# A change to a kernel

A Trainium2 kernel in raw Bass. Each change is traced through the code before it is run; then its result is given, and at the end why.

## The inputs

From the reference program:

~~~python
D_MODEL = 1024
BATCH = 1
SEQ = 512
DEPTH = 2
HEAD_DIM = 64
MIX_WIDTH = D_MODEL
A_HEADS = 4
DIFF_QK_DIM = HEAD_DIM // 2
DIFF_V_DIM = HEAD_DIM
B_HEADS = 6
C_HEADS = 6
DILATED_PATTERNS = ((128, 1), (512, 4), (2048, 16))
Q_BLOCK = 128
ROPE_THETA = 10000.0
D_FF = 2816
CONV_WIDTH = 3
NORM_EPS = 1e-6
SUBLN_EPS = 1e-5
FORGET_BIAS_INIT = 4.0
A_Q = A_HEADS * 2 * DIFF_QK_DIM
A_K = A_HEADS * 2 * DIFF_QK_DIM
A_V = A_HEADS * DIFF_V_DIM
B_W = B_HEADS * HEAD_DIM
C_W = C_HEADS * HEAD_DIM
IN_COLS = A_Q + A_K + A_V + 3 * B_W + 3 * C_W + C_HEADS
DEPTH_2 = 1
CHUNK = 64
N_MEM = 256
D_MIX = D_MODEL
D_RNN = D_MIX // 2
D_ATT = D_MIX - D_RNN
N_RNN_BLOCKS = 8
RNN_BLOCK = D_RNN // N_RNN_BLOCKS
CONV_WIDTH_2 = 4
RG_LRU_C = 8.0
N_ATT_HEADS = 8
ATT_HEAD_DIM = D_ATT // N_ATT_HEADS
LEFT_CHUNKS = 8
BAND = (LEFT_CHUNKS + 1) * CHUNK
REL_CLIP = 128
N_XHEADS = 4
XHEAD_DIM = D_MODEL // N_XHEADS
N_GROUPS = 4
EXPERTS_PER_GROUP = 8
N_EXPERTS = N_GROUPS * EXPERTS_PER_GROUP
def setup_inputs(seed=0):
    out = dict(first_inputs(seed))
    for name, value in second_inputs(seed + 1).items():
        if name != "x":
            out[name + "_2"] = value
    return out
def setup_inputs(seed=0):
    import zlib
    import numpy as np
    out = dict(_drawn_inputs(seed))
    spreads = {}
    factors = {'g_attn': 3.802,
     'subln_g': 3.404,
     'g_mlp': 3.593,
     'conv_b': 3.867,
     'rnn_ba_2': 8.0,
     'rnn_bx_2': 4.858,
     'gn_att_w_2': 3.18,
     'ln2_w_2': 8.0,
     'mem_norm_w_2': 8.0,
     'router_group_b_2': 64.0,
     'router_expert_b_2': 38.352,
     'final_norm_w_2': 7.772,
     'ln3_w_2': 8.0}
    for name, (base, spread) in spreads.items():
        noise = np.random.default_rng([zlib.crc32(name.encode()), seed]).standard_normal(out[name].shape)
        drawn = base * np.exp(spread * noise) if base else spread * noise
        out[name] = jnp.asarray(drawn.astype(out[name].dtype))
    for name, factor in factors.items():
        out[name] = (out[name] * factor).astype(out[name].dtype)
    return out
~~~

## The kernel

This version passes the check below. Parts that the changes do not touch are left out, as marked.

~~~python
import math
from contextlib import ExitStack
import numpy as np
import concourse.bass as bass
from concourse import mybir
P = 128
T = 512
NT = T // P
D = 1024
KD = D // P
DEPTH = 2
HD = 64
A_HEADS, B_HEADS, C_HEADS = 4, 6, 6
# ... lines 14 to 29 left out
GROUPS, PER_GROUP = 4, 8
EXPERTS = GROUPS * PER_GROUP
D_EXP = 512
NR = GROUPS + EXPERTS
BLK = 128
SUB = 64
OVER = 8
BLOCKS = EXPERTS + OVER
PAD_ROW = 4096
TURN = (0, 1, 2, None, 3, 4, None, 5, 6, 7)
TURNS = len(TURN)
SPARE = {q: n for n, q in enumerate(q for q in range(TURNS) if TURN[q] is None)}
# ... lines 42 to 49 left out
SLOTS2 = IN2 + OUT2 + 16
# ... lines 51 to 85 left out
K_ID, K_ON, K_OD, K_OR, K_BO, K_RA, K_RB, K_TRI = (6 * T + P * i for i in range(8))
K_SEL = K_TRI + P
K_TOK = K_SEL + C_HEADS * P
SEL_LO, SEL_TWO = 32, 64
SEL_ROWS = SEL_LO + C_HEADS
K_EI = K_TOK + NT
K_BB = K_EI + EXPERTS
K_BASE = K_BB + OVER
# ... lines 94 to 98 left out
AX = mybir.AxisListType
# ... lines 100 to 127 left out
def build(nc, a):
    with ExitStack() as ctx:
# ... lines 130 to 136 left out
        hT, arena, S, tmp, kc = [sb(n, shape) for n, shape in shared.items()]
# ... lines 138 to 152 left out
        ident, ones, onesD = kc[:, K_ID:K_ID + P], kc[:, K_ON:K_ON + P], kc[:, K_OD:K_OD + P]
        onesR, blk64 = kc[:, K_OR:K_OR + P], kc[:, K_BO:K_BO + P]
        toep = sb("toep", [P, 2, T])
        sq = tmp[:, 0:2 * T].rearrange("p (b t) -> p b t", b=2)
        hn = tmp[:, 2 * T:4 * T].rearrange("p (b t) -> p b t", b=2)
        raw, t1 = sq, hn
# ... lines 159 to 164 left out
        std = sb("std", [P, T])
        rs = sb("rs", [P, T])
# ... lines 167 to 185 left out
        rt = sb("rt", [P, 6, NT, EXPERTS])
# ... lines 187 to 189 left out
        rsm = sb("rsm", [P, 12, NT])
        e32 = sb("e32", [P, 6, EXPERTS])
        i32 = sb("i32", [P, 2, EXPERTS], I32)
        slot_i = sb("slot_i", [P, 2, 2, NT], I32)
        slot_f = sb("slot_f", [P, 2, 2, NT])
        token = sb("token", [P, 2, NT])
        src_c = sb("src_c", [P, BLOCKS], I32)
        src_y = sb("src_y", [P, BLOCKS], I32)
        blkE = sb("blkE", [P, OVER], I32)
        blkU = sb("blkU", [P, OVER], I32)
        blkM = sb("blkM", [P, EXPERTS], I32)
        psum = ctx.enter_context(nc.psum_tensor("bank", [P, 8, 512], F32))
        bank = [psum[:, i, :] for i in range(8)]
# ... lines 203 to 215 left out
        xv = big[:, 12 * T:16 * T].rearrange("p (m c) -> p m c", m=2)
        o2 = v[:, :, T:2 * T]
        a_rec, g_rec = o2, qk[:, 4:8, :]
# ... lines 219 to 225 stand in the diff
              gpad[:, :, :].rearrange("p a t -> p (a t)")[:, 0:D], wgate[:, :, :, :].rearrange("p m c n -> p (m c n)")]
        XS = len(xs)
        xsT = xT[:, 4:8, :].rearrange("p (b k) (j c) -> p b (k j) c", b=2, c=P)
# ... lines 229 to 233 left out
        zero_rows = arena[:, 24576:24576 + D]
        last_is = toep[:, 0, :].rearrange("p (t c) -> p t c", t=NT)
        last_part = toep[:, 1, :].rearrange("p (t c) -> p t c", t=NT)
        last_of = toep[:, 1, :]
        last_bank = ((4, 6, 0, 2), (5, 7, 1, 3))
        last_x = [psum[:, last_bank[0][t]:last_bank[1][t] + 1, :].rearrange("p b c -> p (b c)") for t in range(2)]
        token_std, token_scale = small[:, 40:44], small[:, 44:48]
        y_got_t = ering[:, 3:5, :].rearrange("p r (i c) -> p (r i) c", c=D)
        fw = kc[:, 0:D]
# ... lines 243 to 249 stand in the diff
            mem_turned mem_ready conv2_ready gate_in gate_done gates_ready rec_in rec_a rec_t rec_u rec_s rec_g rec_ready router_in
            logits_out h_tok_ready h_tok_out x_tok_turned x_tok_ready logits_done group_shifted second_shifted
            sel_exp sel_ready count_done slots_in rows_found src_made
            plan_ready xe_in0 xe_in1 xe_in2 xe_in3 xe_in4 xe_turned xeT_ready w_e0 w_e1 w_e2 w_e3 w_e4 w_e5 w_o0 w_o1 w_o2
# ... lines 254 to 285 left out
        def slot_read(eng, l, i):
            if HALVES[i]:
                eng.wait_ge(s["tiles_done"], tiles(l, CUM[i + 1]))
# ... lines 289 to 307 left out
        def tiles(l, n):
            return l * TILES + TILES + n
        block = ctx.enter_context(nc.Block())
        @block.sync
        def _(sp):
# ... lines 313 to 341 left out
                    sp.wait_ge(s["tiles_done"], base(TILES, CUM[j + 1]))
# ... lines 343 to 392 left out
                        sp.wait_ge(s["tiles_done"], tiles(l, 2))
# ... lines 394 to 416 left out
            sp.wait_ge(s["setup_ready"], 1)
# ... lines 418 to 424 left out
            sp.wait_ge(s["tiles_done"], tiles(DEPTH - 1, CUM[SLOTS - DOWN_SLOTS]))
            sp.dma_start(mem_tok, a["mem_2"].rearrange("b (m p) d -> p (b m) d", p=P)).then_inc(s["mem_in"], 16)
            i = 0
            for name, n in (("w_in_2", IN2), ("xk_w_2", 4), ("w_out_2", OUT2), ("xv_w_2", 4), ("xq_w_2", 4), ("xo_w_2", 4)):
                w = a[name][0].rearrange("(k p) n -> p k n", p=P)
                for c in range(n):
                    if i < PROJ_RING:
                        slot_free(DEPTH, i)
                    else:
                        sp.wait_ge(s["tiles_done"], tiles(DEPTH, 2 * (i - PROJ_RING) + 2))
# ... lines 435 to 437 left out
            def load_part(e, slot, m, told):
                w = ew[m][bass.ds(e, 1)].rearrange("e (p k) n -> p (e k) n", k=KD if m < 2 else 4)
                dst = ering[:, 3 * (1 - slot) + m, :].rearrange("p (k n) -> p k n", k=w.shape[1])
                sp.dma_start(dst, w).then_inc(s[told], 16)
            def load_turn(g, q, parts):
# ... lines 443 to 452 left out
                else:
                    e, slot = g * 8 + TURN[q], TURN[q] % 2
                    was = q - 1
                    while TURN[was] is None or TURN[was] % 2 != slot:
                        if TURN[was] is None and TURN[was - 1] % 2 == slot:
                            break
                        was -= 1
                    for m in parts:
                        for half in range(2):
                            sp.wait_ge(s[f"in{half}_done" if m < 2 else f"down{half}_done"], g * TURNS + (was + 1))
                        load_part(e, slot, m, f"w_e{3 * slot + m}")
# ... lines 464 to 474 stand in the diff
                    load_turn(g, q - 1, (2,))
            for q in range(3, TURNS - 1):
                load_turn(BLOCKS // TURNS - 1, q, (0, 1))
# ... lines 478 to 489 left out
        def _(pe):
            mm = nc.tensor.matmul
            pe.sem_inc(s["tiles_done"], TILES)
# ... lines 493 to 499 left out
            for k in range(KD):
                b = bank[4 + k % 2]
                if k >= 2:
                    pe.wait_ge(s["x_updated"], k - 1)
                for t in range(NT):
                    ins = nc.tensor.transpose(b[:, t * P:(t + 1) * P], x_rows[:, t, k * P:(k + 1) * P], ident)
                ins.then_inc(s["x_turned"], 1)
            def keep_busy(b, n, width=T):
                for _ in range(n):
                    mm(b[:, 0:width], onesD, one6[:, 0:width], start=True, stop=True)
# ... lines 510 to 513 left out
            def mod_fold(done, sums, b):
# ... lines 515 to 517 left out
                ins.then_inc(s["mod_turned"], 1)
# ... lines 519 to 524 left out
            def norm_chunk(n, k, b=7):
                pe.wait_ge(s["sq_ready"], n * KD + k + 1)
                mm(bank[b][:, :], onesD, sq[:, k % 2, :], start=k == 0, stop=k == KD - 1).then_inc(s["sq_used"], 1)
            def norm_summed(n):
                pe.wait_ge(s["sq_used"], n * KD + SUMMED)
# ... lines 530 to 559 left out
                            ins.then_inc(s["tiles_done"], 1)
# ... lines 561 to 705 left out
                            half(bank[h % 2], i, j, normed_lo, lambda: [early(l, n) for n in early_slots(h, 0)]).then_inc(s["tiles_done"], 1)
# ... lines 707 to 750 left out
                    ins.then_inc(s["tiles_done"], 1)
# ... lines 752 to 756 left out
                    proj_half(bank[d % 2], i, j, normed_lo).then_inc(s["tiles_done"], 1)
# ... lines 758 to 783 left out
                                ins.then_inc(s["tiles_done"], 1)
# ... lines 785 to 800 left out
                                ins.then_inc(s["tiles_done"], 1)
# ... lines 802 to 830 left out
                    half(bank[h % 2], i, j, normed_lo).then_inc(s["tiles_done"], 1)
# ... lines 832 to 867 left out
                mem_feature(bank[h % 2], XK_AT + h // 2, h % 2).then_inc(s["tiles_done"], 1)
# ... lines 869 to 887 left out
                        proj_half(bank[d % 2], i, j, lo).then_inc(s["tiles_done"], 1)
# ... lines 889 to 896 left out
            def arrived(k):
                pe.wait_ge(s["h_ready"], 5 * KD + (k + 1))
# ... lines 899 to 902 left out
            pe.wait_ge(s["x_updated"], 72)
            for h in range(8):
# ... lines 905 to 908 left out
                mem_token(bank[h % 2], XV_AT + h // 2, h % 2).then_inc(s["tiles_done"], 1)
            i = XQ_AT
            for h in range(8):
# ... lines 912 to 914 left out
                if h == 0:
                    def arrived(k):
                        pe.wait_ge(s["h_ready"], 6 * KD + (k + 1))
                        pe.wait_ge(s["h_lo_ready"], 6 * KD + (k + 1))
                    proj_pair(i, normed_lo, arrived)
                elif h >= 2:
                    proj_half(bank[h % 2], i + h // 2, h % 2, normed_lo).then_inc(s["tiles_done"], 1)
# ... lines 922 to 956 left out
            for t in range(NT):
                ins = nc.tensor.transpose(bank[6][:, t * P:(t + 1) * P], rs[:, t * P:(t + 1) * P], ident)
            ins.then_inc(s["logits_done"], 1)
            keep_busy(bank[1], 7)
            pe.wait_ge(s["sel_ready"], 1)
            for t in range(NT - 1):
# ... lines 963 to 976 stand in the diff
            def turn_rows(i, n, b0=4):
                pe.wait_ge(s[f"xe_in{i}"], n * 16 + 16)
                for k in range(KD):
# ... lines 980 to 1008 left out
            def expert_in(g, q, first=False):
                g, q = g + q // TURNS, q % TURNS
                b, par = g * TURNS + q, q % 2
                if TURN[q] is None:
                    o, slot = g * len(SPARE) + SPARE[q], TURN[q - 1] % 2
# ... lines 1014 to 1028 left out
                else:
                    e, slot = g * 8 + TURN[q], TURN[q] % 2
# ... lines 1031 to 1034 left out
                    for m in range(2):
                        pe.wait_ge(s[f"w_e{3 * slot + m}"], g * 64 + (16 * (TURN[q] // 2) + 16))
                    gate_up(par, slot, 0)
                    second_half(more, gate_up, par, slot, "in1_done")
            def expert_out(g, q, first=False):
                g, q = g + q // TURNS, q % TURNS
                b, par = g * TURNS + q, q % 2
                if TURN[q] is None:
                    o, slot = g * len(SPARE) + SPARE[q], TURN[q - 1] % 2
# ... lines 1044 to 1056 left out
                else:
                    e, slot = g * 8 + TURN[q], TURN[q] % 2
# ... lines 1059 to 1063 left out
                    pe.wait_ge(s[f"w_e{3 * slot + 2}"], g * 64 + (16 * (TURN[q] // 2) + 16))
                    down(par, slot, 0)
                    second_half(more, down, par, slot, "down1_done")
            def expert_turn(g, q, first=False, last=False):
# ... lines 1068 to 1078 left out
                if TURN[(q + 1) % TURNS] is not None:
                    turn_rows((q + 1) % XS, g * (TURNS // XS) + (q + 1) // XS)
                expert_out(g, q - 1, first)
            turn_rows(0, 0)
# ... lines 1083 to 1091 stand in the diff
                    expert_turn(g, q)
            for q in range(2, TURNS):
# ... lines 1094 to 1100 stand in the diff
            def last_rows(t, c):
                for half in range(2):
                    pe.wait_ge(s[f"y{half}_ready"], 2 * (BLOCKS - 1) + c + 1)
                mm(bank[last_bank[c][t]][:, :], last_of[:, t * P:(t + 1) * P], ysb[:, 1, c * T:(c + 1) * T], start=t >= 2, stop=True).then_inc(s["tiles_done"], 1)
# ... lines 1105 to 1114 left out
        def _(act):
            af = nc.scalar.activation
            act.wait_ge(s["setup_ready"], 1)
# ... lines 1118 to 1120 left out
            def norm_sum(n, before, b=7, also=None):
                for k in range(KD):
                    if also is not None:
                        also(k)
                    act.wait_ge(s["x_updated"], before + (k + 1))
                    if k >= 2:
                        act.wait_ge(s["sq_used"], n * KD + (k - 1))
                    af(sq[:, k % 2, :], xT[:, k, :], ACT.Square).then_inc(s["sq_ready"], 1)
                act.wait_ge(s["sq_used"], n * KD + KD)
                af(std[:, :], bank[b][:, :], ACT.Sqrt, bias=epsc[:, 0:1]).then_inc(s["std_ready"], 1)
            def norm_shift(n, shift):
                for k in range(KD):
                    act.wait_ge(s["hn_ready"], n * KD + (k + 1))
                    af(hT_r[:, k, :], hn[:, k % 2, :], ACT.Identity, bias=pc[:, shift + k:shift + k + 1]).then_inc(s["h_ready"], 1)
            def norm_hi(k, hn0):
                act.wait_ge(s["hn_ready"], hn0 + (k + 1))
                af(hT_r[:, k, :], hn[:, k % 2, :], ACT.Copy).then_inc(s["h_ready"], 1)
            def attention(jobs, U, N, J, out, after=None, tail=None):
# ... lines 1139 to 1141 left out
                for j in range(n + LAG + 1):
# ... lines 1143 to 1150 left out
                    if LAG <= j < n + LAG:
                        jj = j - LAG
                        w = (jobs[jj][3] + 1) * P
                        for tile in range(tile0[jj], tile0[jj + 1]):
# ... lines 1155 to 1157 left out
                            af(turned(tile)[:, 0:w], bank[4 + tile % 2][:, 0:w], ACT.Copy).then_inc(s["pt_ready"], 1)
                    if j >= LAG + 2 and last_of_pair(jobs[j - LAG - 2]):
                        pair = jobs[j - LAG - 2][2] // 2
                        act.wait_ge(s["pv_done"], J + (j - LAG - 1))
                        af(out(pair), bank[6 + pair % 2][:, :], ACT.Copy).then_inc(s["o_copied"], 1)
# ... lines 1163 to 1166 left out
                af(out(pair), bank[6 + pair % 2][:, :], ACT.Copy).then_inc(s["o_copied"], 1)
# ... lines 1168 to 1192 left out
                    act.wait_ge(s["tiles_done"], tiles(l, CUM[j + 1]))
                elif HALVES[j]:
                    act.wait_ge(s["tiles_done"], l * TILES + CUM[j + 1])
# ... lines 1196 to 1202 left out
                    act.wait_ge(s["tiles_done"], tiles(DEPTH, 2 * (i - 1)))
                elif HALVES[SLOTS - 2 + i]:
                    act.wait_ge(s["tiles_done"], DEPTH * TILES + CUM[SLOTS - 1 + i])
# ... lines 1206 to 1239 left out
                    act.wait_ge(s["tiles_done"], tiles(l, h + 1))
# ... lines 1241 to 1292 left out
                    act.wait_ge(s["tiles_done"], l * TILES + (TILES + CUM[IN_SLOTS + OUT_SLOTS + n] + 2))
# ... lines 1294 to 1331 left out
            for h in range(2 * IN2):
                if h >= 16:
                    act.wait_ge(s["tiles_done"], tiles(L, h + 1))
# ... lines 1335 to 1337 left out
                    c, t0 = (h - h % 2 - 16) * P, 2 * (h % 2)
# ... lines 1339 to 1384 left out
                act.wait_ge(s["tiles_done"], tiles(L, 2 * XK_AT + h + 1))
# ... lines 1386 to 1415 left out
                act.wait_ge(s["tiles_done"], tiles(L, 2 * XV_AT + h + 1))
# ... lines 1417 to 1423 left out
                act.wait_ge(s["tiles_done"], tiles(L, 2 * XQ_AT + h + 1))
# ... lines 1425 to 1429 left out
            for j in range(n + 4):
# ... lines 1431 to 1436 left out
                if 2 <= j < n + 2:
# ... lines 1438 to 1442 left out
                    af(PTx[:, g % 2, 0:2, qb * P:(qb + 1) * P], bank[4 + jj % 2][:, 0:2 * P].rearrange("p (k q) -> p k q", q=P), ACT.Copy).then_inc(s["pt_ready"], 1)
                if j >= 4 and (j - 4) % NT == NT - 1:
                    g = (j - 4) // NT
                    act.wait_ge(s["pv_done"], G + g + 1)
                    for dt in range(2):
                        af(hT_r[:, 2 * g + dt, :], bank[6 + dt][:, :], ACT.Copy).then_inc(s["o_copied"], 1)
            def x_tok_copy(k):
                act.wait_ge(s["x_tok_turned"], k + 1)
                for pair in range(2):
                    af(xtok_pairs[pair][:, :, k * P:(k + 1) * P], bank[2 + k % 2][:, 2 * pair * P:2 * (pair + 1) * P].rearrange("p (t c) -> p t c", t=2),
                       ACT.Copy).then_inc(s["x_tok_ready"], 1)
            for k in range(KD):
# ... lines 1455 to 1458 left out
                act.wait_ge(s["x_updated"], 72 + k + 1)
                if k >= 2:
                    act.wait_ge(s["sq_used"], 8 * KD + (k - 1))
                af(sq[:, k % 2, :], xT[:, k, :], ACT.Square).then_inc(s["sq_ready"], 1)
# ... lines 1463 to 1465 left out
            af(rs[SUB:P, :], bank[7][SUB:P, :], ACT.Copy).then_inc(s["logits_out"], 1)
            act.wait_ge(s["logits_done"], 2)
            af(token_std, bank[6][:, SUB:SUB + 3 * P + 1:P], ACT.Sqrt, bias=epsc[:, 0:1]).then_inc(s["std_ready"], 1)
            x_tok_copy(KD - 1)
            act.wait_ge(s["x_tok_ready"], 2 * KD)
            act.wait_ge(s["rs_ready"], DEPTH + 3)
            for t in range(NT):
                af(x_rows[:, t, :], xtok[t], ACT.Copy, scale=token_scale[:, t:t + 1]).then_inc(s["h_tok_ready"], 1)
                act.wait_ge(s["h_tok_ready"], t + 1)
                act.dma_start(h_dram[t * P:(t + 1) * P, :], x_rows[:, t, :]).then_inc(s["h_tok_out"], 16)
# ... lines 1476 to 1478 left out
            af(rsm[:, 4, :], rsm[:, 4, :], ACT.Exp).then_inc(s["sel_exp"], 1)
            act.dma_start(fw, bass.AP(a["final_norm_w_2"].tensor, 0, [[0, P], [1, D]])).then_inc(s["fw_in"], 16)
            def expert_silu(b, first=False):
                for half, gate0 in enumerate((SUB, 0)):
# ... lines 1483 to 1485 left out
                    af(eg[half * SUB:(half + 1) * SUB, :], bank[half][gate0:gate0 + SUB, :], ACT.Silu).then_inc(s["silu_e"], 1)
            def copy_act(b):
                act.wait_ge(s["actT_turned"], b + 1)
                af(eaT, bank[6][:, :].rearrange("p (k c) -> p k c", k=4), ACT.Copy).then_inc(s["actT_ready"], 1)
            def copy_out(b, par, sent):
                if sent is not None:
                    act.wait_ge(s[f"y_out{par}"], sent)
                act.wait_ge(s["down0_done"], b + 1)
                for c in range(2):
# ... lines 1495 to 1502 stand in the diff
            expert_silu(2)
            copy_act(1)
            copy_out(1, 1, None)
# ... lines 1506 to 1516 left out
            for c in range(2):
                for half in range(2):
                    act.wait_ge(s[f"down{half}_done"], BLOCKS)
                    af(ysb[half * SUB:(half + 1) * SUB, 1, c * T:(c + 1) * T], bank[2 + half][c * SUB:(c + 1) * SUB, :], ACT.Copy).then_inc(s[f"y{half}_ready"], 1)
            af(small[:, 36:37], epsc[:, 0:1], ACT.Sqrt)
            for t in range(NT):
                if t < 2:
                    act.wait_ge(s["tiles_done"], tiles(DEPTH, 2 * SLOTS2) + 2 * t + 2)
# ... lines 1525 to 1530 left out
        def _(dve):
            vec = nc.vector
            base = [0, 0]
            def link(ins):
                base[1] += 1
                ins.then_inc(s["chain"], 1)
                dve.wait_ge(s["chain"], base[0] + base[1])
            def stt(out, in0, sc, in1, op0, op1):
                return vec.scalar_tensor_tensor(out=out, in0=in0, scalar=sc, in1=in1, op0=op0, op1=op1)
            def log_sigmoid_terms(z, e, t, out, announce, wait_exp):
                stt(e, z, -1.0, z, ALU.mult, ALU.max).then_inc(announce, 1)
# ... lines 1542 to 1565 left out
            vec.memset(small[:, :], 0.0).then_inc(s["setup_ready"], 1)
            dve.wait_ge(s["setup_ready"], 1)
# ... lines 1568 to 1575 left out
            vec.tensor_scalar(pc2[:, E_ROOT:E_ROOT + KD], pc2[:, E_ROOT:E_ROOT + KD], EPS2, None, ALU.add).then_inc(s["fin_gain"], 1)
# ... lines 1577 to 1579 left out
                vec.tensor_copy(xT[:, k, :], bank[4 + k % 2][:, :]).then_inc(s["x_updated"], 1)
# ... lines 1581 to 1604 left out
                    vec.tensor_tensor(rs[:, :], sq[:, 0, :], sq[:, 1, :], ALU.add).then_inc(s["sq_used"], 2)
                elif k > 1:
                    dve.wait_ge(s["sq_used"], n * KD + k)
                    vec.tensor_tensor(rs[:, :], rs[:, :], sq[:, k % 2, :], ALU.add).then_inc(s["sq_used"], 1)
# ... lines 1609 to 1752 left out
            with dve.Fori(0, DEPTH) as l:
                base[0], base[1] = l * CH_LAYER + CH0, 0
                with dve.If(l > 0):
                    proj_rest(l, 0)
                    dve.wait_ge(s["x_updated"], l * 24 + KD)
                    vec.tensor_copy(pc[:, :].rearrange("p (o c) -> p o c", o=1), pcall[:, bass.ds(l, 1), :])
                    dve.wait_ge(s["std_ready"], 2 * l + 1)
                    vec.reciprocal(rs[:, :], std[:, :]).then_inc(s["rs_ready"], 1)
                dve.wait_ge(s["rs_ready"], l + 1)
# ... lines 1762 to 1765 left out
                vec.tensor_tensor(wfz_r[:, 1, :, :], wfz[:, :, :], wfz_r[:, 0, :, :], ALU.subtract).then_inc(s["fz_lo"], 1)
# ... lines 1767 to 1769 left out
                for h in range(2 * IN_SLOTS):
                    if h in ROPE:
# ... lines 1772 to 1784 left out
                        vec.tensor_tensor(qk[:, QK_OF[h], :], t1[:, r % 2, :], rot[:, r % 2, :], ALU.add).then_inc(s["rope_done"], 1)
# ... lines 1786 to 1799 left out
                for t in range(2):
                    dve.wait_ge(s["sub_root"], l * 2 + (t + 1))
                    stt(sub_dev(t), hT[:, t, :], pc[:, C_SUB:C_SUB + 1], sub_dev(t), ALU.mult, ALU.mult).then_inc(s["sub_done"], 1)
                for t in range(2):
                    dve.wait_ge(s["sub_hi"], l * 2 + (t + 1))
                    vec.tensor_tensor(h_lo[:, t, :], sub_dev(t), hT_r[:, t, :], ALU.subtract).then_inc(s["sub_lo"], 1)
                proj_rest(l, IN_SLOTS + 1)
                for d in range(KD):
                    dve.wait_ge(s["tiles_done"], tiles(l, CUM[IN_SLOTS] + d + 1))
# ... lines 1809 to 1813 left out
                    if d == 6:
                        split_lo(l, 0)
                norm(2 * l + 1, C_GM, pc, SH2)
# ... lines 1817 to 1823 stand in the diff
                    hh, f = divmod(n, UP_SLOTS + DOWN_SLOTS)
                    if f < UP_SLOTS:
                        f += hh * FH
# ... lines 1827 to 1832 left out
                        stt(y[:, f % 2, :], gpad[:, f % 2, 0:T], col(0), y[:, f % 2, :], ALU.mult, ALU.add).then_inc(s["conv_done"], 1)
# ... lines 1834 to 1852 left out
            for k in range(KD):
                dve.wait_ge(s["h_ready"], 4 * KD + (k + 1))
                if k == KD // 2:
                    dve.wait_ge(s["mem_turned"], KD)
                stt(h_lo[:, k, :], xT[:, k, :], pc2[:, E_LN1 + k:E_LN1 + k + 1], hT_r[:, k, :], ALU.mult, ALU.subtract).then_inc(s["h_lo_ready"], 1)
# ... lines 1858 to 1861 left out
            dve.wait_ge(s["std_ready"], 2 * L + 1)
            vec.reciprocal(late_scale, std[:, :]).then_inc(s["rs_ready"], 1)
            dve.wait_ge(s["rs_ready"], DEPTH + 1)
            def take(h):
                dve.wait_ge(s["tiles_done"], tiles(L, h + 1))
# ... lines 1867 to 1884 left out
            def rec_root(c):
# ... lines 1886 to 1888 left out
                stt(r_gate[c], h_rec[c % 2], 2.0, r_gate[c], ALU.mult, ALU.mult).then_inc(s["rec_u"], 1)
# ... lines 1890 to 1902 left out
                    vec.tensor_tensor(total, parts[0] if k == 1 else total, parts[k], ALU.add).then_inc(s["sq_used"], 1)
# ... lines 1904 to 1911 left out
            vec.tensor_copy(token_rs, bank[6][:, 0:3 * P + 1:P]).then_inc(s["rs_ready"], 1)
# ... lines 1913 to 1967 left out
            def group_scaled(grp):
                src, g = ((xc, E_GR), (o2, E_GA))[grp]
                for k in range(CT):
                    stt(S[:, k, :], src[:, k, :], pc2[:, g + k:g + k + 1], rs[:, :], ALU.mult, ALU.mult).then_inc(s["g_ready"], 1)
            def group_rest(grp):
                for k in range(CT):
                    at = CT * grp + k
                    dve.wait_ge(s["h_ready"], 5 * KD + (at + 1))
                    vec.tensor_tensor(h_lo[:, at, :], S[:, k, :], hT_r[:, at, :], ALU.subtract).then_inc(s["h_lo_ready"], 1)
            dve.wait_ge(s["std_ready"], 7)
# ... lines 1978 to 1984 left out
            dve.wait_ge(s["std_ready"], 8)
# ... lines 1986 to 1992 left out
            def to_x(i, beside=None):
                for d in range(KD):
                    dve.wait_ge(s["tiles_done"], tiles(L, 2 * i + d + 1))
# ... lines 1996 to 2008 left out
            dve.wait_ge(s["x_updated"], 64)
# ... lines 2010 to 2035 left out
            dve.wait_ge(s["router_in"], 48)
            vec.memset(wrt_pad[:, KD * NR:(KD - 1) * NR + SUB], 0.0)
# ... lines 2038 to 2043 stand in the diff
            dve.wait_ge(s["std_ready"], 10)
            vec.reciprocal(token_scale, token_std).then_inc(s["rs_ready"], 1)
            dve.wait_ge(s["rs_ready"], DEPTH + 3)
            tt = vec.tensor_tensor
            for t in range(NT):
                ins = stt(rlog[:, t, :], bank[6][:, t * P:t * P + NR], token_scale[:, t:t + 1], rb[:, :], ALU.mult, ALU.add)
# ... lines 2050 to 2060 left out
            tt(rg4[:, 0, :, :], glog, rsm[:, 0, :].unsqueeze(2).to_broadcast([P, NT, GROUPS]), ALU.subtract).then_inc(s["group_shifted"], 1)
            link(vec.tensor_scalar(rg4[:, 2, :, :], rg4[:, 2, :, :], 1.0, -NEG, ALU.subtract, ALU.mult))
            el = rt[:, 0, :, :]
            for t in range(NT):
                ins = tt(el[:, t, :].rearrange("p (g e) -> p g e", g=GROUPS), rlog[:, t, GROUPS:NR].rearrange("p (g e) -> p g e", g=GROUPS),
                         rg4[:, 2, t, :].unsqueeze(2).to_broadcast([P, GROUPS, PER_GROUP]), ALU.add)
            link(ins)
            first_max(el, EXPERTS, rsm[:, 1, :], rt[:, 1, :, :], rt[:, 2, :, :])
            link(stt(el, rt[:, 2, :, :], 3.0 * NEG, el, ALU.mult, ALU.add))
# ... lines 2070 to 2080 stand in the diff
            link(vec.tensor_scalar(i32[:, 1, :], i32[:, 0, :], shift, shift, ALU.arith_shift_right, ALU.logical_shift_left))
            link(vec.tensor_copy(e32[:, 1, :], i32[:, 1, :]))
            link(vec.tensor_tensor_scan(e32[:, 2, :], one6[:, 0:EXPERTS], e32[:, 1, :], 0.0, ALU.mult, ALU.add))
            base_of = kc[:, K_BASE:K_BASE + EXPERTS]
# ... lines 2085 to 2126 stand in the diff
                    for half in range(2):
                        dve.wait_ge(s[f"in{half}_done"], b - 1)
                for k in (0, 4):
                    gain = gcol[:, k:k + 4].unsqueeze(2).to_broadcast([P, 4, P])
                    ins = tt(xsT[:, par, k:k + 4, :], bank[b0 + k // 4][:, :].rearrange("p (k c) -> p k c", k=4), gain, ALU.mult)
                ins.then_inc(s["xeT_ready"], 1)
            def expert_act(b, first=False):
                if not first:
                    dve.wait_ge(s["actT_turned"], b)
                for half in range(2):
                    at = slice(half * SUB, (half + 1) * SUB)
                    dve.wait_ge(s["silu_e"], b * 2 + (half + 1))
                    tt(ea[at, :], eg[at, :], bank[half][at, :], ALU.mult).then_inc(s["act_e"], 1)
            def expert_copy(b, par, sent):
                if sent is not None:
                    dve.wait_ge(s[f"y_out{par}"], sent)
                dve.wait_ge(s["down1_done"], b + 1)
                for c in range(2):
# ... lines 2145 to 2150 stand in the diff
            link(vec.tensor_scalar(rsm[:, 6, :], rsm[:, 4, :], 1.0, None, ALU.add))
            link(tt(rsm[:, 6, :], rsm[:, 6, :], rsm[:, 5, :], ALU.mult))
            link(vec.reciprocal(rsm[:, 7, :], rsm[:, 6, :]))
            link(tt(rsm[:, 8, :], rsm[:, 7, :], rsm[:, 4, :], ALU.mult))
            link(vec.tensor_scalar(slot_f[:, 0, :, :], slot, -float(BLK * COLUMN[BLOCKS - 1]), None, ALU.add))
            for j, part in enumerate((last_is, last_part)):
                for t in range(NT):
                    ins = vec.tensor_scalar(part[:, t, :], row_ids, slot_f[:, 0, j, t:t + 1], rsm[:, 7 + j, t:t + 1], ALU.is_equal, ALU.mult)
# ... lines 2159 to 2164 stand in the diff
            expert_act(2)
            expert_rows(3, 1)
            expert_copy(1, 1, None)
# ... lines 2168 to 2184 left out
            def last_add(t):
                for c in range(2):
                    dve.wait_ge(s["tiles_done"], tiles(DEPTH, 2 * SLOTS2) + 2 * t + c + 1)
                    ins = tt(xtok[t][:, c * T:(c + 1) * T], xtok[t][:, c * T:(c + 1) * T], bank[last_bank[c][t]][:, :], ALU.add)
                ins.then_inc(s["y_used"], 1)
            def scaled(t):
                dve.wait_ge(s["fin_std"], t + 1)
                link(vec.reciprocal(small[:, 36 + t:37 + t], small[:, 36 + t:37 + t]))
                stt(xtok[t], last_x[t] if t < 2 else xtok[t], small[:, 36 + t:37 + t], fw, ALU.mult, ALU.mult).then_inc(s["out_ready"], 1)
# ... lines 2194 to 2200 left out
        def _(pool):
            pool.wait_ge(s["plan_ready"], 1)
            pool.wait_ge(s["h_tok_out"], 16 * NT)
            pool.wait_ge(s["x_tok_turned"], KD)
            def take_rows(b):
                if b >= XS:
                    pool.wait_ge(s["xe_turned"], b - XS + 1)
                pool.indirect_dma_start(xs[b % XS], None, h_dram, bass.IndirectOffsetOnAxis(src_c[:, COLUMN[b]:COLUMN[b] + 1], 0),
                                        bounds_check=T - 1, oob_is_err=False).then_inc(s[f"xe_in{b % XS}"], 16)
            def give_rows(b):
                for half in range(2):
# ... lines 2212 to 2222 stand in the diff
                give_rows(b)
def constants():
    k = np.zeros((P, NK), np.float32)
    p, pos = np.arange(P), np.arange(T, dtype=np.float32)
    for at_c, at_s, at_r, dim in ((K_CA, K_SA, K_RA, HD // 2), (K_CB, K_SB, K_RB, HD)):
        inv = (1.0 / (np.float32(10000.0) ** (np.arange(0, dim, 2, dtype=np.float32) / np.float32(dim)))).astype(np.float32)
        ang = inv[(p % dim) % (dim // 2)][:, None] * pos[None, :]
# ... lines 2230 to 2287 left out
~~~

## The check

Each version is built for the chip and then run in the instruction-level simulator with its race detector on. The run must end, and the outputs must be finite and agree with the reference within bounds. A version can fail by a data race, a semaphore race, a deadlock, NaN or inf, wrong values, a read of memory that it has not written, or a refusal by the build. The simulator fills memory that was never written with NaN and refuses most reads of bytes that still belong to an earlier tile.

## Change 1, to the kernel above

~~~diff
--- before.py
+++ after.py
@@ -219,7 +219,12 @@
         squares = [sq[:, 0, :], sq[:, 1, :], rot[:, 0, :], rot[:, 1, :]]
         o_lo = [kc_r[:, d * T:(d + 1) * T] if d < 6 else arena_r[:, 22528 + d * T:22528 + (d + 1) * T] for d in range(KD)]
         row_is = wgate[:, :, :, :]
-        block_is = toep[:, 1, 0:2 * NT * BLOCKS].rearrange("p (j t b) -> p j t b", j=2, t=NT)
+        place_of = toep[:, 1, :].rearrange("p (j t b) -> p j t b", j=2, t=NT)
+        row_spare = sq[:, :, :].rearrange("p j (t c) -> p j t c", t=NT)
+        spare_is = std[:, 64:128].rearrange("p (j t b) -> p j t b", j=2, t=NT)
+        place_spare = std[:, 256:384].rearrange("p (j t b) -> p j t b", j=2, t=NT)
+        rank_of = std[:, 400:408].rearrange("p (j t) -> p j t", j=2)
+        pad_cols = std[:, 416:480]
         row_ids, block_ids = kc[:, K_RA:K_RA + P], kc[:, K_RB:K_RB + BLOCKS]
         ering = arena[:, 0:24576].rearrange("p (r c) -> p r c", r=6)
         xs = [xT[:, 0:2, :].rearrange("p k t -> p (k t)"), xT[:, 2:4, :].rearrange("p k t -> p (k t)"), kc[:, D:2 * D],
@@ -243,7 +248,7 @@
         names = """consts_in tables_in mod_copied x_in rows_in small_in w6_in mod_in0 mod_in1 mod_in2 mod_in3 mod_in4 mod_in5 mod_in6 mod_in7
             mod_rest0 mod_rest1
             w_in0 w_in1 w_in2 w_in3 w_in4 rows_turned cols_copied silu_c lam_exp lam2 sub_root mod_used
-            next_added mod_turned x_turned x_updated setup_ready rs_ready fin_gain fin_root sq_ready sq_used std_ready hn_ready h_ready
+            last_turned mod_turned x_turned x_updated setup_ready rs_ready fin_gain fin_root sq_ready sq_used std_ready hn_ready h_ready
             tiles_done down_done acc_copied rot_done rope_done fz_done z_ready z_abs z_exp decay_ready chain s_done
             max_ready exp_done p_ready t_done pt_ready pv_done o_copied sub_sq sub_sum sub_std sub_done
             hi_ready lo_ready h_lo_ready o_low sub_hi sub_lo fz_hi fz_lo g_ready gated_hi gated_lo_ready gpad_ready conv_done silu_done act_ready toep_in0 toep_in1 toep_in2 toep_in3 mem_in mem_sq mem_std mem_scaled
@@ -464,11 +469,14 @@
             sp.wait_ge(s["o_copied"], DEPTH * PAIRS + HEADS2 // 2 + 2 * XHEADS)
             for m in range(3):
                 load_part(0, 0, m, f"w_e{m}")
+            sp.wait_ge(s["tiles_done"], tiles(DEPTH, 2 * (SLOTS2 - 1)))
+            load_part(1, 1, 0, "w_e3")
             sp.wait_ge(s["tiles_done"], tiles(DEPTH, 2 * SLOTS2))
-            for m in range(3):
+            sp.wait_ge(s["h_tok_out"], 16 * NT)
+            for m in (1, 2):
                 load_part(1, 1, m, f"w_e{3 + m}")
-            sp.wait_ge(s["plan_ready"], 2)
             load_turn(0, 2, (0, 1))
+            sp.wait_ge(s["plan_ready"], 3)
             for g in range(BLOCKS // TURNS - 1):
                 for q in range(3, TURNS + 3):
                     load_turn(g, q, (0, 1))
@@ -963,14 +971,15 @@
                 mm(bank[4][:, (t + 1) * EXPERTS:NT * EXPERTS].rearrange("p (t e) -> p t e", e=EXPERTS), ones,
                    rt[:, 5, t, :].unsqueeze(1).to_broadcast([P, NT - 1 - t, EXPERTS]), start=t == 0, stop=False)
             for t0, t1 in ((1, NT), (0, 1)):
-                mm(bank[4][:, t0 * EXPERTS:t1 * EXPERTS].rearrange("p (t e) -> p t e", t=t1 - t0), kc[:, K_TRI:K_TRI + P], rt[:, 5, t0:t1, :], start=t0 == 0, stop=True)
-            ins = mm(bank[5][:, 0:NT * EXPERTS], ones, rt[:, 5, :, :].rearrange("p t e -> p (t e)"), start=True, stop=True)
+                ins = mm(bank[4][:, t0 * EXPERTS:t1 * EXPERTS].rearrange("p (t e) -> p t e", t=t1 - t0), kc[:, K_TRI:K_TRI + P], rt[:, 5, t0:t1, :], start=t0 == 0, stop=True)
             ins.then_inc(s["count_done"], 1)
-            keep_busy(bank[1], 7)
+            mm(bank[5][:, 0:NT * EXPERTS], ones, rt[:, 5, :, :].rearrange("p t e -> p (t e)"), start=True, stop=True).then_inc(s["count_done"], 1)
+            mm(bank[6][:, 0:SUB], ones, pad_cols, start=True, stop=False)
+            keep_busy(bank[1], 1)
             for j in range(2):
                 pe.wait_ge(s["rows_found"], j + 1)
                 for t in range(NT):
-                    ins = mm(bank[6][:, 0:BLOCKS], row_is[:, j, t, :], block_is[:, j, t, :], start=j == 0 and t == 0, stop=j == 1 and t == NT - 1)
+                    ins = mm(bank[6][:, 0:SUB], row_is[:, j, t, :], place_of[:, j, t, :], start=False, stop=j == 1 and t == NT - 1)
             ins.then_inc(s["src_made"], 1)
             keep_busy(bank[1], 6)
             pe.wait_ge(s["plan_ready"], 2)
@@ -1083,9 +1092,16 @@
             turn_rows(1, 0, 2)
             expert_in(0, 0, True)
             pe.wait_ge(s["rows_found"], 3)
+            mm(bank[6][:, 0:2 * OVER], ones, pad_cols[:, 0:2 * OVER], start=True, stop=False)
+            for j in range(2):
+                for t in range(NT):
+                    ins = mm(bank[6][:, 0:2 * OVER], row_spare[:, j, t, :], place_spare[:, j, t, :], start=False, stop=j == 1 and t == NT - 1)
+            ins.then_inc(s["src_made"], 1)
+            pe.wait_ge(s["rows_found"], 4)
             for t in range(NT):
                 ins = nc.tensor.transpose(bank[7][:, t * P:(t + 1) * P], last_is[:, t, :], ident)
             ins.then_inc(s["src_made"], 1)
+            pe.wait_ge(s["plan_ready"], 3)
             expert_turn(0, 1, True)
             for g in range(BLOCKS // TURNS - 1):
                 for q in range(2, TURNS + 2):
@@ -1094,7 +1110,7 @@
                 expert_turn(BLOCKS // TURNS - 1, q, last=q == TURNS - 1)
             turn_act(BLOCKS - 1)
             expert_out(BLOCKS // TURNS - 1, TURNS - 1)
-            pe.wait_ge(s["plan_ready"], 3)
+            pe.wait_ge(s["last_turned"], 1)
             def own_rows(t, c):
                 pe.wait_ge(s["y_added"], t + 1)
                 mm(bank[last_bank[c][t]][:, :], ident, xtok[t][:, c * T:(c + 1) * T], start=True, stop=False)
@@ -1495,8 +1511,8 @@
                     af(ysb[0:SUB, par, c * T:(c + 1) * T], bank[2][c * SUB:(c + 1) * SUB, :], ACT.Copy).then_inc(s["y0_ready"], 1)
             act.wait_ge(s["h_tok_out"], 16 * NT)
             expert_silu(0, True)
-            act.wait_ge(s["src_made"], 2)
-            af(last_of, bank[7][:, :], ACT.Copy).then_inc(s["plan_ready"], 1)
+            act.wait_ge(s["src_made"], 3)
+            af(last_of, bank[7][:, :], ACT.Copy).then_inc(s["last_turned"], 1)
             expert_silu(1)
             copy_act(0)
             copy_out(0, 0, None)
@@ -1817,7 +1833,7 @@
                 with dve.If(l < DEPTH - 1):
                     dve.wait_ge(s["mod_turned"], (l + 1) * MOD_BLOCKS + 1)
                     nxt = pcall[:, bass.ds(next_layer(l), 1), SH1:GT1]
-                    vec.tensor_tensor(nxt, nxt, bank[6][:, 0:2 * KD].rearrange("p (o c) -> p o c", o=1), ALU.add).then_inc(s["next_added"], 1)
+                    vec.tensor_tensor(nxt, nxt, bank[6][:, 0:2 * KD].rearrange("p (o c) -> p o c", o=1), ALU.add)
                 for n in range(MLP_SLOTS):
                     if n + 1 < MLP_SLOTS:
                         split_lo(l, n + 1)
@@ -2038,6 +2054,10 @@
             for k in range(KD):
                 ins = vec.tensor_scalar(wrt[:, k, :], wrt[:, k, :], pc2[:, E_LN3 + k:E_LN3 + k + 1], None, ALU.mult)
             ins.then_inc(s["fin_gain"], 1)
+            vec.memset(zero_rows, 0.0)
+            vec.memset(pad_cols, float(PAD_ROW) / P)
+            for j in range(2):
+                vec.tensor_scalar(token[:, j, :], kc[:, K_TOK:K_TOK + NT], float(j * T - PAD_ROW), None, ALU.add)
             to_x(XO_AT)
             dve.wait_ge(s["logits_done"], 1)
             vec.tensor_copy(rs[0:NR, :], bank[7][0:NR, :]).then_inc(s["logits_out"], 1)
@@ -2070,11 +2090,23 @@
             first_max(el, EXPERTS, rsm[:, 2, :], rt[:, 1, :, :], rt[:, 3, :, :])
             tt(rt[:, 5, :, :], rt[:, 2, :, :], rt[:, 3, :, :], ALU.add).then_inc(s["sel_ready"], 1)
             tt(rsm[:, 4, :], rsm[:, 2, :], rsm[:, 1, :], ALU.subtract).then_inc(s["second_shifted"], 1)
-            vec.memset(zero_rows, 0.0)
+            picked, wide = rt[:, 2:4, :, :], [P, 2, NT, EXPERTS]
+            tt(place_of[:, :, :, 0:EXPERTS], picked, token[:, 0:1, :].unsqueeze(3).to_broadcast(wide), ALU.mult)
+            link(tt(place_of[:, :, :, EXPERTS:SUB], picked, token[:, :, :].unsqueeze(3).to_broadcast(wide), ALU.mult))
+            rank = bank[4][:, 0:NT * EXPERTS].rearrange("p (t e) -> p t e", t=NT)
+            dve.wait_ge(s["count_done"], 1)
+            link(tt(rt[:, 0:2, :, :], picked, rank.unsqueeze(1).to_broadcast(wide), ALU.mult))
+            link(vec.tensor_reduce(rank_of, rt[:, 0:2, :, :], AX.X, ALU.add))
+            dve.wait_ge(s["slots_in"], 16)
             for j in range(2):
-                vec.tensor_scalar(token[:, j, :], kc[:, K_TOK:K_TOK + NT], float(j * T - PAD_ROW), None, ALU.add)
-            dve.wait_ge(s["count_done"], 1)
+                tt(row_is[:, j, :, :], row_ids.unsqueeze(1).to_broadcast([P, NT, P]), rank_of[:, j, :].unsqueeze(2).to_broadcast([P, NT, P]), ALU.is_equal).then_inc(s["rows_found"], 1)
+            dve.wait_ge(s["count_done"], 2)
             link(vec.tensor_reduce(e32[:, 5, :], bank[5][:, 0:NT * EXPERTS].rearrange("p (t e) -> p e t", t=NT), AX.X, ALU.add))
+            link(vec.tensor_scalar(e32[:, 4, :], e32[:, 5, :], float(SUB), None, ALU.is_gt))
+            dve.wait_ge(s["src_made"], 1)
+            vec.tensor_copy(src_c[:, 0:EXPERTS], bank[6][:, 0:EXPERTS]).then_inc(s["plan_ready"], 1)
+            vec.tensor_copy(blkM[:, :], e32[:, 4, :])
+            vec.tensor_copy(src_y[:, 0:EXPERTS], bank[6][:, EXPERTS:SUB]).then_inc(s["plan_ready"], 1)
             link(vec.tensor_scalar(e32[:, 0, :], e32[:, 5, :], -1.0, float(BLK - 1), ALU.add, ALU.max))
             link(vec.tensor_copy(i32[:, 0, :], e32[:, 0, :]))
             shift = int(math.log2(BLK))
@@ -2085,42 +2117,14 @@
             link(stt(e32[:, 3, :], e32[:, 2, :], float(BLK * (EXPERTS - 1)), e32[:, 1, :], ALU.add, ALU.subtract))
             link(tt(e32[:, 3, :], e32[:, 3, :], base_of, ALU.subtract))
             each = lambda x: x.unsqueeze(1).to_broadcast([P, NT, EXPERTS])
-            rank, pos = bank[4][:, 0:NT * EXPERTS].rearrange("p (t e) -> p t e", t=NT), rt[:, 4, :, :]
+            pos = rt[:, 4, :, :]
             link(vec.tensor_scalar(rt[:, 1, :, :], rank, float(BLK), None, ALU.is_ge))
             link(tt(rt[:, 1, :, :], rt[:, 1, :, :], each(e32[:, 3, :]), ALU.mult))
             link(tt(pos, rank, each(base_of), ALU.add))
             link(tt(pos, pos, rt[:, 1, :, :], ALU.add))
-            for j in range(2):
-                link(tt(rt[:, 1, :, :], rt[:, 2 + j, :, :], pos, ALU.mult))
-                link(vec.tensor_reduce(rsm[:, 10 + j, :], rt[:, 1, :, :], AX.X, ALU.add))
+            link(tt(rt[:, 0:2, :, :], picked, pos.unsqueeze(1).to_broadcast(wide), ALU.mult))
             slot = rsm[:, 10:12, :]
-            link(vec.tensor_copy(slot_i[:, 0, :, :], slot))
-            link(vec.tensor_scalar(slot_i[:, 1, :, :], slot_i[:, 0, :, :], shift, shift, ALU.arith_shift_right, ALU.logical_shift_left))
-            link(vec.tensor_copy(slot_f[:, 0, :, :], slot_i[:, 1, :, :]))
-            link(tt(slot_f[:, 1, :, :], slot, slot_f[:, 0, :, :], ALU.subtract))
-            dve.wait_ge(s["slots_in"], 16)
-            for j in range(2):
-                wide = [P, NT, BLOCKS]
-                link(tt(block_is[:, j, :, :], block_ids.unsqueeze(1).to_broadcast(wide), slot_f[:, 0, j, :].unsqueeze(2).to_broadcast(wide), ALU.is_equal))
-                link(tt(block_is[:, j, :, :], block_is[:, j, :, :], token[:, j, :].unsqueeze(2).to_broadcast(wide), ALU.mult))
-                wide = [P, NT, P]
-                tt(row_is[:, j, :, :], row_ids.unsqueeze(1).to_broadcast(wide), slot_f[:, 1, j, :].unsqueeze(2).to_broadcast(wide), ALU.is_equal).then_inc(s["rows_found"], 1)
-            dve.wait_ge(s["src_made"], 1)
-            made = bank[6][:, 0:BLOCKS]
-            link(vec.tensor_scalar(std[:, 64:64 + BLOCKS], made, float(T - PAD_ROW), float(T), ALU.is_ge, ALU.mult))
-            link(stt(rs[:, 64:64 + BLOCKS], made, float(PAD_ROW), std[:, 64:64 + BLOCKS], ALU.add, ALU.subtract))
-            vec.tensor_copy(src_c[:, :], rs[:, 64:64 + BLOCKS]).then_inc(s["plan_ready"], 1)
-            link(vec.tensor_scalar(e32[:, 4, :], e32[:, 5, :], float(SUB), None, ALU.is_gt))
-            vec.tensor_copy(blkM[:, :], e32[:, 4, :])
-            cmp = toep[:, 0, 0:OVER * EXPERTS].rearrange("p (b e) -> p b e", b=OVER)
-            link(tt(cmp, e32[:, 2, :].unsqueeze(1).to_broadcast([P, OVER, EXPERTS]), kc[:, K_BB:K_BB + OVER].unsqueeze(2).to_broadcast([P, OVER, EXPERTS]), ALU.is_le))
-            link(vec.tensor_reduce(std[:, 0:OVER], cmp, AX.X, ALU.add))
-            link(vec.tensor_scalar(rs[:, 0:OVER], std[:, 0:OVER], float(EXPERTS), None, ALU.is_lt))
-            vec.tensor_copy(blkU[:, :], rs[:, 0:OVER])
-            link(vec.tensor_scalar(std[:, 0:OVER], std[:, 0:OVER], float(EXPERTS - 1), None, ALU.min))
-            vec.tensor_copy(blkE[:, :], std[:, 0:OVER])
-            link(vec.tensor_scalar(std[:, 128:128 + BLOCKS], made, float(PAD_ROW), None, ALU.add))
-            vec.tensor_copy(src_y[:, :], std[:, 128:128 + BLOCKS]).then_inc(s["plan_ready"], 1)
+            link(vec.tensor_reduce(slot, rt[:, 0:2, :, :], AX.X, ALU.add))
             def expert_rows(b, par, first=False, b0=4):
                 dve.wait_ge(s["xe_turned"], b + 1)
                 if not first:
@@ -2145,6 +2149,26 @@
                     vec.tensor_copy(ysb[SUB:P, par, c * T:(c + 1) * T], bank[3][c * SUB:(c + 1) * SUB, :]).then_inc(s["y1_ready"], 1)
             expert_rows(0, 0, True)
             expert_rows(1, 1, True, 2)
+            link(vec.tensor_copy(slot_i[:, 0, :, :], slot))
+            link(vec.tensor_scalar(slot_i[:, 1, :, :], slot_i[:, 0, :, :], shift, shift, ALU.arith_shift_right, ALU.logical_shift_left))
+            link(vec.tensor_copy(slot_f[:, 0, :, :], slot_i[:, 1, :, :]))
+            link(tt(slot_f[:, 1, :, :], slot, slot_f[:, 0, :, :], ALU.subtract))
+            few = [P, 2, NT, OVER]
+            spare_ids = block_ids[:, EXPERTS:BLOCKS].unsqueeze(1).unsqueeze(1).to_broadcast(few)
+            link(tt(spare_is, spare_ids, slot_f[:, 0, :, :].unsqueeze(3).to_broadcast(few), ALU.is_equal))
+            link(tt(place_spare[:, :, :, 0:OVER], spare_is, token[:, 0:1, :].unsqueeze(3).to_broadcast(few), ALU.mult))
+            link(tt(place_spare[:, :, :, OVER:2 * OVER], spare_is, token[:, :, :].unsqueeze(3).to_broadcast(few), ALU.mult))
+            for j in range(2):
+                ins = tt(row_spare[:, j, :, :], row_ids.unsqueeze(1).to_broadcast([P, NT, P]), slot_f[:, 1, j, :].unsqueeze(2).to_broadcast([P, NT, P]), ALU.is_equal)
+            ins.then_inc(s["rows_found"], 1)
+            dve.wait_ge(s["rows_found"], 3)
+            cmp = toep[:, 0, 0:OVER * EXPERTS].rearrange("p (b e) -> p b e", b=OVER)
+            link(tt(cmp, e32[:, 2, :].unsqueeze(1).to_broadcast([P, OVER, EXPERTS]), kc[:, K_BB:K_BB + OVER].unsqueeze(2).to_broadcast([P, OVER, EXPERTS]), ALU.is_le))
+            link(vec.tensor_reduce(std[:, 0:OVER], cmp, AX.X, ALU.add))
+            link(vec.tensor_scalar(rs[:, 0:OVER], std[:, 0:OVER], float(EXPERTS), None, ALU.is_lt))
+            vec.tensor_copy(blkU[:, :], rs[:, 0:OVER])
+            link(vec.tensor_scalar(std[:, 0:OVER], std[:, 0:OVER], float(EXPERTS - 1), None, ALU.min))
+            link(vec.tensor_copy(blkE[:, :], std[:, 0:OVER]))
             dve.wait_ge(s["sel_exp"], 1)
             link(vec.tensor_reduce(rsm[:, 5, :], rg4[:, 0, :, :], AX.X, ALU.add))
             dve.wait_ge(s["sel_exp"], 2)
@@ -2159,6 +2183,9 @@
             link(ins)
             tt(last_is, last_is, last_part, ALU.add).then_inc(s["rows_found"], 1)
             expert_act(0, True)
+            dve.wait_ge(s["src_made"], 2)
+            vec.tensor_copy(src_c[:, EXPERTS:BLOCKS], bank[6][:, 0:OVER])
+            vec.tensor_copy(src_y[:, EXPERTS:BLOCKS], bank[6][:, OVER:2 * OVER]).then_inc(s["plan_ready"], 1)
             expert_act(1)
             expert_rows(2, 0)
             expert_copy(0, 0, None)
@@ -2212,11 +2239,15 @@
                     pool.wait_ge(s[f"y{half}_ready"], 2 * b + 2)
                 pool.indirect_dma_start(ys_dram, bass.IndirectOffsetOnAxis(src_y[:, COLUMN[b]:COLUMN[b] + 1], 0), ysb[:, b % 2, :], None,
                                         bounds_check=2 * T - 1, oob_is_err=False).then_inc(s[f"y_out{b % 2}"], 16)
-            for b in range(XS):
+            first_spare = next(iter(SPARE))
+            for b in range(first_spare):
                 take_rows(b)
             pool.wait_ge(s["plan_ready"], 2)
             pool.indirect_dma_start(ys_dram, bass.IndirectOffsetOnAxis(src_y[:, COLUMN[BLOCKS - 1]:COLUMN[BLOCKS - 1] + 1], 0), zero_rows, None,
                                     bounds_check=2 * T - 1, oob_is_err=False).then_inc(s["y_out1"], 16)
+            pool.wait_ge(s["plan_ready"], 3)
+            for b in range(first_spare, XS):
+                take_rows(b)
             for b in range(BLOCKS - 1):
                 if b + XS < BLOCKS:
                     take_rows(b + XS)
~~~

### Trace

1. Hunks in order.
- Views: `block_is` goes. `place_of` (toep half 1), `row_spare` (`sq`), and `spare_is`, `place_spare`, `rank_of`, `pad_cols` (all in `std`) come in.
- Names: `next_added` becomes `last_turned`.
- sync: `w_e3` loads earlier; parts 1 and 2 wait on `h_tok_out`; `plan_ready` 3 gates the later turns.
- PE plan: `count_done` is split into 1 and 2; `pad_cols` seeds bank 6; 64 columns accumulate with `start=False`.
- PE experts: a spare-plan matmul in bank 6, `rows_found` 3 and 4, `plan_ready` 3; the tail waits on `last_turned`.
- ACT: `src_made` 3, then `last_turned`.
- DVE: `next_added` increment dropped; `zero_rows`, `pad_cols` and `token` set before `to_x(XO_AT)`; expert columns found from rank; slot arithmetic for spares moved behind `expert_rows(1, ...)`; spare columns copied after `expert_act(0, True)`.
- Pool: three gathers first, two after `plan_ready` 3.

2. View sizes. `place_of` is 2*4*64 = 512 columns, exactly one half of `toep`. In `std`: `spare_is` 64:128 is 2*4*8, `place_spare` 256:384 is 2*4*16, `rank_of` is 8, `pad_cols` is 64. They are disjoint, and disjoint from `std[:, 0:OVER]`. `row_spare` is 2*512. Whether hidden views also share `tmp` is not shown.

3. Does the seed give the right index? `pad_cols` holds 4096/128 = 32; `ones` sums 128 partitions to 4096. One match adds `tok - 4096` or `tok + j*512 - 4096`, giving `tok` and `j*512 + tok`. An empty row stays at 4096, beyond both bounds checks. A rank of 128 or more matches no `row_ids`, so it leaves the main columns alone. The seed matmul has `start=True`, later ones `start=False`, and `keep_busy` writes bank 1, so the accumulation holds. This uses expert e at column e; `COLUMN` is left out, though spares at `BLK * (EXPERTS - 1)` plus a rank from 128 fit columns 32 to 39.

4. Who writes these operands before PE reads them? `pad_cols` is set on DVE long before `sel_ready`, which PE waits for before the seed. `place_of` precedes both `rows_found` increments and the second half is linked. `slots_in` is waited for before `row_ids` is read. `row_is` lies in `wgate`, which is also xs[4]; the gather into xs[4] now waits for `plan_ready` 3, well after `src_made` 1.

5. Semaphore values. `rows_found`: 1 and 2 from the main loop, 3 from the spare rows, 4 from `last_is`. `src_made`: 1 main, 2 spare, 3 last transposes. `plan_ready`: 1 after `src_c`, 2 after `src_y`, 3 after the spare columns; all are DVE increments now. The ACT increment moved to `last_turned`, whose only waiter is the PE tail. The counts agree.

6. Is there a cycle? Pool gathers blocks 0 to 2 after `plan_ready` 1 (`first_spare` = 3). PE turns blocks 0 and 1, DVE scales them, then reaches `rows_found` 3 and 4. PE gives `src_made` 2 and 3; ACT's `silu_e` for block 0 precedes its `src_made` 3 wait. DVE passes `expert_act(0, True)` and `src_made` 2, then gives `plan_ready` 3, which frees PE, Pool and sync. Nothing circular in the printed lines.

7. Bank 6 between its uses. The old logits reads by DVE precede `sel_ready`, and the ACT read precedes `std_ready` 10, which DVE awaited. DVE's two copies carry `plan_ready` 1 and 2, and PE waits for 2. The spare matmul is later than that, and its reads carry `plan_ready` 3, which PE awaits before `expert_turn(0, 1, True)`. Closed.

8. Bank 4: `plan_ready` 2 used to come after the whole plan; what still reads bank 4 after it now? `rank = bank[4][:, 0:NT * EXPERTS]...`. Its first use, `tt(rt[:, 0:2, :, :], picked, rank...)`, comes before `plan_ready`. After the `src_y` copy gives `plan_ready` 2, DVE runs seven linked operations (max, copy, shifts, copy, scan, two base steps). Only then does it run `vec.tensor_scalar(rt[:, 1, :, :], rank, float(BLK), None, ALU.is_ge)` and, later, `tt(pos, rank, each(base_of), ALU.add)`. Both read bank 4, columns 0:128.

9. Does PE write bank 4 in that stretch? PE waits for `plan_ready` 2 and goes to `turn_rows(0, 0)`, whose default is `b0=4`. Its consumer `expert_rows(0, 0, True)` reads `bank[b0 + k // 4]`, banks 4 and 5, so the eight transposes land there; k = 0 to 3 fill all 512 columns of bank 4, `rank` included.

10. What could order the late reads before that write? The printed wait inside `turn_rows` is `xe_in0` at 16. The gather behind it waits for `plan_ready` 1, `h_tok_out` and `x_tok_turned`, all without reference to the later `rank` reads. DVE's own wait for `xe_turned` 1 follows its reads, so it orders DVE after PE, the wrong direction. The rest of the `turn_rows` body is left out; the old code's first call needed nothing more, since `plan_ready` 2 then came after every `rank` read.

11. Is the distance in time a defence? The gather costs about two microseconds and the DVE chain is of similar length, but neither waits for the other. The Trainium skill's PSUM page says that a TensorE write and a VectorE read of one bank and quadrant at the same time raise a collision error, and asks for a semaphore guard by bank. If PE arrives first, `rank` is transposed row data and the spare slots go wrong. Bank 5 differs: its count reduction is linked before `plan_ready` 1.

12. Remaining places. `last_part` overwrites `place_of` only after `src_made` 1. `cmp` in toep half 0 is reduced under a link before `last_is`. `src_c` and `src_y` are written in disjoint columns, and spare columns are used behind `plan_ready` 3. `blkE` and `blkU` finish before it too. Whether early `zero_rows` and early `w_e3` overlap live projection data depends on hidden ring lines; no claim is made.

13. Forecast: the counts and the index arithmetic hold and no deadlock shows. The unordered pair is DVE's late `rank` reads of bank 4 against PE's `turn_rows(0, 0)` transposes, exposed by moving `plan_ready` 2 ahead of them. A race on PSUM should be reported first; wrong values would be its secondary effect. The hidden body of `turn_rows` is the remaining doubt.

Verdict before the run: it fails with a data race (chance of passing: 17 in 100).

### Result

The version failed with a data race.

~~~text
PsumBankConflict: PSUM bank conflict (core 0): PE WRITE(bank) and the earlier DVE READ(bank) both use PSUM bank 4, partitions 0-31, and nothing orders them: the earlier instruction is DVE instruction #2051 and engine PE is only synchronized with DVE instructions through #2041.
Prior Instruction I-18514 : DVE TensorTensor wait:S[chain]>=480 out=[dt.float32@rt_set+512:[[768, 128], [1, 128]]] in=[dt.float32@bank_set+2048:[[4096, 128], [1, 128]], dt.float32@kc_set+4908:[[4940, 128], [0, 4], [1, 32]]] op=AluOpType.add  update:S[chain]++1
Current Instruction I-8303 :  PE Matmult wait:S[xe_in0]>=16 out=[dt.float32@bank_set+2048:[[4096, 128], [1, 128]]] in=[dt.float32@kc_set+3072:[[4940, 128], [1, 128]], dt.float32@xT_set:[[4096, 128], [8, 128]]] start_tensor_calc=True stop_tensor_calc=True is_transpose=True tile_size=(128, 128) tile_position=(0, 0) 
~~~

## Trying a fix

Steps 8 to 10 found it: PE's Matmult waiting on `xe_in0` writes bank 4. DVE #2051, the `rank` plus `base_of` add, reads it, while PE is synchronized only through #2041. Copying `rank` into `pos` before `plan_ready` keeps the early release and serves both late reads.

~~~diff
--- before.py
+++ after.py
@@ -2096,4 +2096,6 @@
             rank = bank[4][:, 0:NT * EXPERTS].rearrange("p (t e) -> p t e", t=NT)
             dve.wait_ge(s["count_done"], 1)
+            pos = rt[:, 4, :, :]
+            link(vec.tensor_copy(pos, rank))
             link(tt(rt[:, 0:2, :, :], picked, rank.unsqueeze(1).to_broadcast(wide), ALU.mult))
             link(vec.tensor_reduce(rank_of, rt[:, 0:2, :, :], AX.X, ALU.add))
@@ -2118,8 +2120,7 @@
             link(tt(e32[:, 3, :], e32[:, 3, :], base_of, ALU.subtract))
             each = lambda x: x.unsqueeze(1).to_broadcast([P, NT, EXPERTS])
-            pos = rt[:, 4, :, :]
-            link(vec.tensor_scalar(rt[:, 1, :, :], rank, float(BLK), None, ALU.is_ge))
+            link(vec.tensor_scalar(rt[:, 1, :, :], pos, float(BLK), None, ALU.is_ge))
             link(tt(rt[:, 1, :, :], rt[:, 1, :, :], each(e32[:, 3, :]), ALU.mult))
-            link(tt(pos, rank, each(base_of), ALU.add))
+            link(tt(pos, pos, each(base_of), ALU.add))
             link(tt(pos, pos, rt[:, 1, :, :], ALU.add))
             link(tt(rt[:, 0:2, :, :], picked, pos.unsqueeze(1).to_broadcast(wide), ALU.mult))
~~~

Every DVE read of bank 4 for `rank` now finishes under a link before `plan_ready` 1, so PE's wait for 2 covers them. Slot 4 of `rt` is not read by PE's counting, which takes slot 5, and no printed line writes it before `pos` is used. The extra link raises the `chain` count by one, which `link` tracks itself. What remains is a second fault in hidden ring or scratch lines that the first report masked. Chance of passing: 80 in 100.

The patched version passed the check.

The run confirms that no unordered access of bank 4 or anything else is left for the check to report; the patched version was not run on a chip. The patch cures the fault and keeps the early `plan_ready`. One more linked DVE operation now stands before `rows_found` 1 and `plan_ready` 1. No printed line shows another place to mend.

## Why change 1 failed

The rule is in the Trainium skill's PSUM page: a TensorE write and a VectorE read of one bank and quadrant need ordering. By that page a chip raises an error if they overlap, and the colliding read mostly returns wrong data. An earlier PE write would also destroy the ranks. Change 1 was not run on a chip. In the passing kernel `plan_ready` 2 came after every `rank` read; the change left two of them behind it.

The trace in hindsight. Steps 8 to 10 decided the case, and they hold. The seven operations counted in step 8, plus the comparison, the multiply and the add, give the ten from #2042 to #2051.

Step 9 inferred the bank from `expert_rows`, because the body of `turn_rows` is left out; the message confirms bank 4 and the `xe_in0` wait. That also settles step 13's doubt. Step 11's "of similar length" for the DVE chain is a guess and carries no weight.

The doubts in steps 2 and 12 about hidden users of `tmp` and the early `zero_rows` and `w_e3` writes rest on left-out lines. Those choices remain in the patched version, which met no fault there under the check.

To carry over. When a change moves a semaphore increment earlier, list every access that the old position covered, reads as well as writes, and in PSUM by bank and quadrant. For each one still behind the new position, find another wait that holds back the next conflicting access, or move the access ahead of the increment.
